# A change to a kernel

A Trainium2 kernel in raw Bass for eight cores. Each change is traced through the code before it is run; then its result is given, and at the end why.

## The inputs

From the reference program:

~~~python
D_MODEL = 1024
BATCH = 16
SEQ = 2048
DEPTH = 1
DEC_BATCH = 128
DEC_SEQ = 8
PAST_LEN = 16384
PAGE_SIZE = 128
N_HEADS = 8
QK_NOPE = 64
QK_ROPE = 32
QK_HEAD = QK_NOPE + QK_ROPE
V_HEAD = 64
Q_LORA = 384
KV_LORA = 256
ROPE_THETA = 10000.0
ATTN_SCALE = QK_HEAD ** -0.5
Q_BLOCK = 128
CONV_DIM = 512
CONV_WIDTH = 3
D_FF = int(math.ceil(8 * D_MODEL / 3 / 256)) * 256
ALPHA = (2.0 * DEPTH) ** 0.25
BETA = (8.0 * DEPTH) ** -0.25
LN_EPS = 1e-5
RMS_EPS = 1e-6
SPLITS = [Q_LORA, Q_LORA + KV_LORA, Q_LORA + KV_LORA + QK_ROPE, Q_LORA + KV_LORA + QK_ROPE + 3 * CONV_DIM]
N_IN = SPLITS[-1] + 2 * D_MODEL
def setup_inputs(seed: int = 0) -> dict:
    key = jax.random.key(seed)
    ks = jax.random.split(key, 32)
    n_pages = PAST_LEN // PAGE_SIZE
    n_pool = -(-5 * DEC_BATCH * n_pages // 4)
    L = DEPTH
    def nrm(k, shape, scale):
        return jax.random.normal(k, shape, jnp.float32) * scale
    page_table = jax.random.permutation(ks[5], n_pool)[:DEC_BATCH * n_pages].reshape(DEC_BATCH, n_pages).astype(jnp.int32)
    return {
        'x_prompt': nrm(ks[0], (BATCH, SEQ, D_MODEL), 1.0),
        'x_sample': nrm(ks[1], (DEC_BATCH, DEC_SEQ, D_MODEL), 1.0),
        'cache_kv_latent': nrm(ks[2], (L, n_pool, PAGE_SIZE, KV_LORA), 1.0),
        'cache_k_rope': nrm(ks[3], (L, n_pool, PAGE_SIZE, QK_ROPE), 1.0),
        'state_conv': nrm(ks[4], (L, DEC_BATCH, CONV_WIDTH - 1, CONV_DIM), 1.0),
        'page_table': page_table,
        'c_prompt': nrm(ks[6], (BATCH, D_MODEL), 1.0),
        'c_sample': nrm(ks[7], (DEC_BATCH, D_MODEL), 1.0),
        'w_ada': nrm(ks[8], (L, D_MODEL, 6 * D_MODEL), 0.5 * D_MODEL ** -0.5),
        'b_ada': nrm(ks[9], (L, 6 * D_MODEL), 0.01),
        'w_in': nrm(ks[10], (L, D_MODEL, N_IN), D_MODEL ** -0.5),
        'q_norm_g': 1.0 + nrm(ks[11], (L, Q_LORA), 0.01),
        'kv_norm_g': 1.0 + nrm(ks[12], (L, KV_LORA), 0.01),
        'w_uq': nrm(ks[13], (L, Q_LORA, N_HEADS * QK_HEAD), Q_LORA ** -0.5),
        'w_ukv': nrm(ks[14], (L, KV_LORA, N_HEADS, QK_NOPE + V_HEAD), KV_LORA ** -0.5),
        'w_oa': nrm(ks[15], (L, N_HEADS * V_HEAD, D_MODEL), BETA * (N_HEADS * V_HEAD) ** -0.5),
        'conv_w': nrm(ks[16], (L, CONV_WIDTH, CONV_DIM), CONV_WIDTH ** -0.5),
        'w_oc': nrm(ks[17], (L, CONV_DIM, D_MODEL), BETA * CONV_DIM ** -0.5),
        'w_o': nrm(ks[18], (L, D_MODEL, D_MODEL), BETA * D_MODEL ** -0.5),
        'ln1_g': 1.0 + nrm(ks[19], (L, D_MODEL), 0.01),
        'ln1_b': nrm(ks[20], (L, D_MODEL), 0.01),
        'w_ff1': nrm(ks[21], (L, D_MODEL, D_FF), D_MODEL ** -0.5),
        'w_ff3': nrm(ks[22], (L, D_MODEL, D_FF), D_MODEL ** -0.5),
        'w_ff2': nrm(ks[23], (L, D_FF, D_MODEL), BETA * D_FF ** -0.5),
        'ln2_g': 1.0 + nrm(ks[24], (L, D_MODEL), 0.01),
        'ln2_b': nrm(ks[25], (L, D_MODEL), 0.01),
    }
~~~

## The kernel

This version passes the check below. Parts that the changes do not touch are left out, as marked.

~~~python
import numpy as np
import ml_dtypes
from contextlib import ExitStack
import concourse.bass as bass
import concourse.mybir as mybir
from concourse.bass_utils import run_bass_kernel_spmd
F32 = mybir.dt.float32
BF16 = mybir.dt.bfloat16
I32 = mybir.dt.int32
AF = mybir.ActivationFunctionType
ALU = mybir.AluOpType
AX = mybir.AxisListType
D = 1024
NH = 8
# ... lines 15 to 19 left out
NIN = 4256
# ... lines 21 to 25 left out
PB, SB, T = 2, 16, 8
# ... lines 27 to 34 left out
NV = PB + SB
TS = 4
SW = 128 * TS
NFC = DFF // 128
NFG = NFC // 2
# ... lines 40 to 42 left out
NH2 = 3
NWR = 3
WNAMES = (("w_ada", D, 6 * D), ("w_in", D, NIN), ("w_uq", QL, NH * QKH), ("w_ukv", KVL, NH * 128), ("w_oa", NH * VH, D),
          ("w_oc", CD, D), ("w_o", D, D), ("w_ff1", D, DFF), ("w_ff3", D, DFF), ("w_ff2", DFF, D))
def build(SEQ, NPG, NPOOL):
    NST = SEQ // SW
    NS = PB * NST
# ... lines 50 to 65 left out
    wd = {n: din(n, [a, b]) for n, a, b in WNAMES}
    bada_d = din("b_ada", [1, 6 * D]); badaf_d = din("b_adaf", [128, 16])
# ... lines 68 to 77 left out
    cbT_d = dtmp("cbT_d", [NS + 1, 128, 4, SW], BF16)
    w13_d = dtmp("w13_d", [NFG, 128, 2, 8, 256], BF16); adap_d = dtmp("adap_d", [PB, 4 * D], F32); adas_d = dtmp("adas_d", [SB, T, 4 * D], F32)
    base = (nc.sbuf_base + 191) // 64 * 64
    mark = {"at": base}
    def sb(name, shape, dt=F32):
        off = mark["at"]
        n = 1
        for s in shape[1:]:
            n *= s
        mark["at"] = off + (n * (2 if dt == BF16 else 4) + 31) // 32 * 32
        assert mark["at"] <= nc.sbuf_usable_end, (name, mark["at"])
        return nc.alloc_sbuf_tensor_at("sb_" + name, list(shape), dt, offset=off)
    def sem(name):
        return es.enter_context(nc.semaphore(name))
# ... lines 92 to 127 left out
    w1_begin = mark["at"]
# ... lines 129 to 131 left out
    w_kv2 = sb("w_kv2", [128, 2, NH * 128], BF16)
    mark["at"] = kv_begin
    cb2 = sb("cb2", [128, 4, SW], BF16)
    assert mark["at"] <= w1_begin
    mark["at"] = c_end
    wada = sb("wada", [128, 8, 2 * D], BF16); cTf = sb("cTf", [128, 8, NV])
    assert mark["at"] <= c_end + NXB * TOK * LAT * 2 + 8192 + 1024 + 4096
    mark["at"] = w1_begin
    w_in1 = sb("w_in1", [128, 8, GATE0], BF16); w_uq = sb("w_uq", [128, 3, NH * QKH], BF16)
    hT = [sb(f"hT{i}", [128, 8, SW], BF16) for i in range(2)]; xr = [sb(f"xr{i}", [128, SW]) for i in range(NXR)]
    Z = sb("Z", [128, TS, CONV0])
    nb_begin = mark["at"]
    nb = sb("nb", [128, TS, KR0], BF16); nT = sb("nT", [128, 5, SW], BF16)
    krt = sb("krt", [128, TS, QKR]); krb = sb("krb", [128, TS, QKR], BF16)
    rt1 = [sb(f"rt1_{i}", [128, NH, QKR]) for i in range(2)]; rt2 = [sb(f"rt2_{i}", [128, NH, QKR]) for i in range(2)]
    qb = [sb(f"qb{i}", [128, NH, QKH], BF16) for i in range(2)]; qTp = sb("qTp", [QKH, NH, SW], BF16)
    ks_begin = mark["at"]
    Kst = sb("Kst", [QKN, NH, SW], BF16); krS = sb("krS", [QKR, 1, SW], BF16)
    vs_begin = mark["at"]
    Vst = sb("Vst", [128, NH, TS, VH + 1], BF16)
    u_begin = mark["at"]
    U = sb("U", [128, 4, 2 + SW])
    cg_begin = mark["at"]
    cg = [sb(f"cg{i}", [128, SW]) for i in range(2)]; cvt = [sb(f"cvt{i}", [128, SW]) for i in range(2)]; cbT = sb("cbT", [128, 4, SW], BF16)
    p_end = mark["at"]
    mark["at"] = vs_begin
    Us = sb("Us", [128, 4, SB, 2 + T])
    mark["at"] = nb_begin
    wukT = sb("wukT", [64, NH, KVL], BF16)
    mark["at"] = cg_begin
# ... lines 162 to 168 stand in the diff
    w_g = sb("w_g", [128, 8, 2 * D], BF16); w_oa = sb("w_oa", [128, 4, D], BF16); w_oc = sb("w_oc", [128, 4, D], BF16)
    tg_begin = mark["at"]
    TG = sb("TG", [128, 2, SW])
    mark["at"] = att_end
    wq = [sb(f"wq{i}", [128, 8, D], BF16) for i in range(2)]; badat = sb("badat", [NV, 4 * D])
    assert mark["at"] <= tg_begin
# ... lines 175 to 181 stand in the diff
    assert mark["at"] <= kv_begin - 1024
    mark["at"] = kv_begin
# ... lines 184 to 195 stand in the diff
    more_aT(att_end)
    mark["at"] = att_end
    w_f2 = sb("w_f2", [128, NFC, D], BF16); g2bc = sb("g2bc", [128, D])
    more_aT(nc.sbuf_usable_end)
    mark["at"] = b_begin
# ... lines 201 to 213 stand in the diff
    bank_out = [sem(f"bank_out{i}") for i in range(8)]
    ps_full = sem("ps_full")
    ring_at, small_at, small = [0], [0], [6, 7]
    n_full = [0]
# ... lines 218 to 229 left out
    def full(*k):
        return ps_full, filled_at[k]
    def freed(*k):
        return bank_out[bank_of[k]], freed_at[k]
    const_ld, c_ld, w1_ld, wada_ld, bada_ld = (sem(n) for n in ("const_ld", "c_ld", "w1_ld", "wada_ld", "bada_ld")); wq_ld = [sem("wq_ld0"), sem("wq_ld1")]
    ada_st = sem("ada_st"); c_silu = sem("c_silu"); adaf_rdy = sem("adaf_rdy")
    x_ld = [sem(f"x_ld{i}") for i in range(NXR)]
    hs_rdy, h_rdy, hT_st = sem("hs_rdy"), sem("h_rdy"), sem("hT_st")
    sq_rdy, sd_rdy, rinv_rdy, nb_rdy, ckv_rdy, lat_st = (sem(n) for n in ("sq_rdy", "sd_rdy", "rinv_rdy", "nb_rdy", "ckv_rdy", "lat_st"))
    krt_rdy, krb_rdy, kr_st = sem("krt_rdy"), sem("krb_rdy"), sem("kr_st")
    qnope_rdy, qr_rdy = sem("qnope_rdy"), sem("qr_rdy")
    cg_rdy, cb_st, cvo_st, us_ld, us_rdy, cvo_rdy = (sem(n) for n in ("cg_rdy", "cb_st", "cvo_st", "us_ld", "us_rdy", "cvo_rdy"))
    k_st, v_st, q_st, q_ld = sem("k_st"), sem("v_st"), sem("q_st"), [sem("q_ld0"), sem("q_ld1")]; k_ld = [sem(f"k_ld{i}") for i in range(NH)]; v_ld = [sem(f"v_ld{i}") for i in range(NH)]
    kv_ones, qrz_zero, qrz_act, qrz_dve, eps_rdy = sem("kv_ones"), sem("qrz_zero"), sem("qrz_act"), sem("qrz_dve"), sem("eps_rdy")
    nm_rdy, pv_done, o_rdy, oT_st = sem("nm_rdy"), sem("pv_done"), sem("o_rdy"), sem("oT_st")
# ... lines 245 to 251 stand in the diff
    g2_ld, ln2_ld, g1_ld = sem("g2_ld"), sem("ln2_ld"), sem("g1_ld")
    silu_rdy, mv2_rdy, lsd2_rdy, nmr2_rdy, xh2_rdy, y_rdy = (sem(n) for n in ("silu_rdy", "mv2_rdy", "lsd2_rdy", "nmr2_rdy", "xh2_rdy", "y_rdy"))
    y_st = [sem(f"y_st{i}") for i in range(NR)]; xr_ld = [sem(f"xr_ld{i}") for i in range(NR)]
    dve_step, act_step = sem("dve_step"), sem("act_step")
# ... lines 256 to 272 left out
    def chunks_of(si):
        return [(t, d) for t in range(TS) for d in range(si + 1)]
# ... lines 275 to 278 left out
    order = [b * NST + q for b in range(PB) for q in range(NST, 0, -1)]
    place = {p: i for i, p in enumerate(order)}
    heads = [(p, hh) for p in order for hh in range(NH)]
    blks = [(j, i) for j, (p, hh) in enumerate(heads) for i in range(len(blocks_of((p - 1) % NST)))]
    def last_block(j):
        return len(blocks_of((heads[j][0] - 1) % NST)) - 1
    blk_no = {ji: k for k, ji in enumerate(blks)}
    def pv_val(p, hh):
        j = place[p] * NH + hh
        return blk_no[j, last_block(j)] + 1
    def chunks_at(j, i):
        if j + 2 >= len(heads):
            return []
        cs, n = chunks_of((heads[j + 2][0] - 1) % NST), last_block(j) + 1
        return [(t, d) for c, (t, d) in enumerate(cs) if c * n // len(cs) == i]
# ... lines 294 to 297 left out
    def page_unit(i):
        return (i // (NU + 1)) * NU + i % (NU + 1) - 1
    def unit_of_page(n):
        return (n // NU) * (NU + 1) + n % NU + 1
# ... lines 302 to 308 stand in the diff
            y += 1
            while k < h0 + (h1 - h0) * y // n_yield:
                third(k)
                k += 1
        assert y == n_yield and k == h1, (y, n_yield)
    def group_a(a):
        return a // NST if a < NS else PB
    NROW = NS * TS + 1
    MERGES = [p - 1 for p in order] + [NS]
# ... lines 318 to 323 stand in the diff
        i = place[heads[blks[k][0]][0]]
        if i == 0:
            return []
        a, k0, k1 = MERGES[i - 1], step0[i] + (20 if i == 1 else 4), step0[i + 1]
# ... lines 328 to 332 left out
    def row_at(a, c):
        t = (c - 10) // 3
        return (a + 1) * TS + t if c >= 10 and c % 3 == 1 and t < TS and (a + 1) * TS + t < NROW else None
    def turned_after(a, t):
        return [n for n in ((a + 1) * TS + i for i in ((0, 1), (2,), (3,), ())[t]) if n < NROW]
    def w_use(a, g):
# ... lines 339 to 346 stand in the diff
    def pe_program(h):
        def open1(*k):
            if k[0] in SMALL:
# ... lines 350 to 375 left out
        def mm(o, lhs, rhs, KC):
            for kc in range(KC):
                m = h.matmul(o, lhs(kc), rhs(kc), start=kc == 0, stop=kc == KC - 1)
            return m
        def proj(p):
# ... lines 381 to 411 left out
            if p:
                yield
                h.wait_ge(*freed("nT", p, nt - 1))
# ... lines 415 to 434 left out
            else:
                h.wait_ge(*freed("nT", 0, 0))
# ... lines 437 to 457 left out
        def rowmax(j, t, d):
            p, hh = heads[j]
            if t == 0 and d == 0:
                if hh == 0:
                    h.wait_ge(q_ld[place[p] % 2], 16 * (place[p] // 2 + 1))
                if place[p] % NST == 0:
                    h.wait_ge(k_ld[hh], 16 * (place[p] // NST + 1))
# ... lines 465 to 472 left out
        def maxrow(j):
            h.wait_ge(nm_rdy, j + 1)
            open1("mr", j)
            o = bank_bf("mr", j)
            for t in range(TS):
                m = h.transpose(o[QKH:QKH + 2, t * 128:(t + 1) * 128], nm[j % 2][:, t, :], ident[:])
            filled(m)
        def scores(k):
# ... lines 481 to 485 left out
            if i == 0:
                h.wait_ge(*freed("mr", j))
            for kt, q0, off in blk:
                diag = kt >= k0
                w = SW - q0
                m = h.matmul(o[:, off:off + w], Kt[0:QKH + 2, hh, kt * 128:(kt + 1) * 128], qT[place[p] % 2][0:QKH + 2, hh, q0:SW], start=True, stop=not diag)
# ... lines 492 to 494 left out
        def values(k):
            j, i = blks[k]
            p, hh = heads[j]
            k0 = 4 * ((p - 1) % NST)
            if i == 0:
                h.wait_ge(v_ld[hh], 16 * (place[p] // NST + 1))
                if j:
                    h.wait_ge(o_rdy, j)
            h.wait_ge(*freed("st", k))
            for kt, q0, off in blocks_of((p - 1) % NST)[i]:
# ... lines 505 to 507 left out
            m.then_inc(pv_done, 1)
        def out_transposes(p):
            h.wait_ge(o_rdy, (place[p] + 1) * NH)
            open2("oT", p)
            o = dbl_bf("oT", p)
# ... lines 513 to 516 left out
        def gate_rows(i):
            h.wait_ge(wq_ld[i % 2], 16 * 8 * (i // 2 + 1))
            o = open2("at", i)
            for c in range(2):
# ... lines 521 to 533 stand in the diff
                    j, i = blks[k]
                    scores(k)
                    for t, d in chunks_at(j, i):
                        rowmax(j + 2, t, d)
                    if i == maxrow_at(j) and j + 1 < len(heads):
                        maxrow(j + 1)
# ... lines 540 to 545 left out
                if k >= 3 and blks[k - 3] == ((j3 := blks[k - 3][0]), last_block(j3)) and heads[j3][1] == NH - 1:
                    out_transposes(heads[j3][0])
                if k < len(blks):
                    yield
            out_transposes(order[-1])
        def sample_queries():
            h.wait_ge(*freed("qb", 0, 0))
            h.wait_ge(*freed("wuk", 1))
            for kc in range(2):
                o = open2("qa", kc)
                for hh in range(NH):
# ... lines 557 to 580 left out
        def sample_scores(i):
            pr, k = unit(i)
            if k == 0:
                if i == 0:
                    h.wait_ge(*freed("qa", 1))
                    h.wait_ge(qrz_act, 2)
                    h.wait_ge(qrz_dve, 2)
                    h.wait_ge(*freed("krT", 0))
# ... lines 589 to 597 left out
            for a in range(2):
                for kc in range(2):
                    h.wait_ge(*freed("xt", i, a, kc))
            h.wait_ge(*freed("xr", i))
# ... lines 602 to 611 left out
        def sample_weights(i):
            pr, k = unit(i)
            h.wait_ge(*freed("s", i))
# ... lines 615 to 619 left out
        def sample_values(i):
            pr, k = unit(i)
            o = open1("pv", i)
            h.wait_ge(*freed("pt", i))
# ... lines 624 to 636 left out
        def sample_out():
            h.wait_ge(*freed("ol", NPAIR - 1))
            h.wait_ge(wk_ld, 16 * 2)
            o = open1("of")
            for hh in range(NH):
                for kc in range(2):
                    m = h.matmul(o[(hh % 2) * 64:(hh % 2) * 64 + 64, (hh // 2) * 128:(hh // 2) * 128 + 128], w_kv2[:, kc, hh * 128 + QKN:(hh + 1) * 128], OLT[:, kc, hh, :],
                                 start=kc == 0, stop=kc == 1, skip_group_check=True)
            filled(m)
        def merge(a, mc, part):
# ... lines 647 to 653 stand in the diff
                o = open1("g", a, mc, part)
# ... lines 655 to 660 stand in the diff
                    h.wait_ge(*freed("oT", a + 1))
            o = open2("yy", a, mc)
            mm(o[:, 0:n], lambda kc: w_oa[:, kc, cc], lambda kc: oT[:, kc, 0:n], 4)
            filled(mm(o[:, 512:512 + n], lambda kc: w_oc[:, kc, cc], lambda kc: cb2[:, kc, 0:n], 4))
        def h2_transposes(n):
            h.wait_ge(h2_rdy, n + 1)
            open1("h2T", n)
            o = bank_bf("h2T", n)
            for j in range(8):
                m = h.transpose(o[:, j * 128:(j + 1) * 128], h2[n % NH2][:, j * 128:(j + 1) * 128], ident[:])
            filled(m)
        def out_row(n):
            a, t = rows_of(n)
            if n == 0:
                h.wait_ge(wo_ld, 16 * 8)
            if t == 0:
# ... lines 677 to 683 stand in the diff
            for t in range(tiles_a(a)):
                h.wait_ge(*freed("h2T", a * TS + t))
            for c in range(NFC):
                i, v = w_use(a, c // 2)
                if c % 2 == 0:
                    h.wait_ge(fw_ld[i], 16 * v)
                o = open2("ff", a, c)
                for f in range(2):
                    m = mm(o[:, f * 512:f * 512 + n], lambda kc: w_slot[i][:, f, kc, (c % 2) * 128:(c % 2) * 128 + 128], lambda kc: h2Tb[:, kc, 0:n], 8)
# ... lines 693 to 695 left out
        def ffn_down(a):
            if a == 0:
                h.wait_ge(f2_ld, 16 * 11)
            for t in range(tiles_a(a)):
                o = open2("f2", a, t)
                for c in range(2):
                    for k in range(NFC):
                        if t == 0 and c == 0:
                            h.wait_ge(*freed("ff", a, k))
                        m = h.matmul(o[:, c * 512:(c + 1) * 512], aT[k][:, t * 128:(t + 1) * 128], w_f2[:, k, c * 512:(c + 1) * 512], start=k == 0, stop=k == NFC - 1)
# ... lines 706 to 716 left out
        for kc in range(2):
# ... lines 718 to 722 left out
        for _ in proj(0):
# ... lines 724 to 758 left out
    def act_program(h):
# ... lines 760 to 764 left out
        def out(ins, *k):
            ins.then_inc(freed(*k)[0], 1)
            past.append(freed(*k))
        def after(n=2):
            if len(past) >= n:
                h.wait_ge(*past[-n])
        def modulate(p, kc):
            b = (p - 1) // NST
            c = 8 * p + kc
            if kc == 0:
                if p > 1:
                    h.wait_ge(*full("b", p - 2, 3))
                    h.wait_ge(hT_st, 16 * (p - 1))
# ... lines 778 to 781 left out
        def proj(p):
# ... lines 783 to 803 left out
            def gate(j):
                h.wait_ge(*full("cv", p, j))
                if j >= 2:
                    h.wait_ge(*freed("cv", p, j - 2))
                elif p:
                    h.wait_ge(*freed("cv", p - 1, j + 2))
# ... lines 810 to 831 left out
            if p:
# ... lines 833 to 835 left out
                h.wait_ge(k_st, 16 * 9 * (p - 1))
# ... lines 837 to 842 left out
                h.wait_ge(v_st, 16 * (p - 1))
# ... lines 844 to 849 left out
                yield
            for i, (what, t) in enumerate(second_half(nt)):
                if i in yields_at(nt):
                    yield
                    ahead()
                if what == "uq":
                    if t >= 2:
                        h.wait_ge(*full("qb", p, t - 2))
                    elif p:
# ... lines 859 to 863 left out
                elif what == "cv":
# ... lines 865 to 867 left out
            yield
        def maxrow(j):
            p, hh = heads[j]
            h.wait_ge(*full("mr", j))
            if place[p] > 1 and hh == 0:
                h.wait_ge(pv_done, pv_val(order[place[p] - 2], NH - 1))
# ... lines 874 to 880 stand in the diff
                blk = blocks_of((heads[j][0] - 1) % NST)[i]
                w = 1024 if len(blk) > 1 else 256
                h.wait_ge(*full("st", k))
                if k >= 3:
                    h.wait_ge(pv_done, k - 2)
                after()
                src = dbl("st", k) if len(blk) > 1 else bank("st", k)
                out(h.activation(out=PTb[k % 3][:, 0:w], in_=src[:, 0:w], func=AF.Exp, scale=SCALE), "st", k)
                if i == maxrow_at(j) and j + 1 < len(heads):
                    maxrow(j + 1)
                for part in parts_at(k):
                    merge(*part)
                yield
# ... lines 894 to 927 left out
        for _ in proj(0):
            pass
        h.wait_ge(qrz_zero, 1)
        h.wait_ge(*freed("qb", 0, 0))
# ... lines 932 to 934 left out
        for kc in range(8):
# ... lines 936 to 956 left out
        def h2_out(n):
            t = n % TS
            h.wait_ge(*full("h2T", n))
# ... lines 960 to 980 left out
        for a in range(NS + 2):
            nt = tiles_a(a - 1) if a else 0
            for c in range(NFC):
# ... lines 984 to 987 left out
                if a <= NS:
                    n = 128 * tiles_a(a)
                    h.wait_ge(*full("ff", a, c))
                    if c >= 2:
                        h.wait_ge(*freed("ff", a, c - 2))
                    elif a:
                        h.wait_ge(*freed("ff", a - 1, NFC - 2 + c))
# ... lines 995 to 1006 left out
    def dve_program(h):
# ... lines 1008 to 1012 left out
        def out(ins, *k):
            ins.then_inc(freed(*k)[0], 1)
            past.append(freed(*k))
        def after(n=2):
# ... lines 1017 to 1026 left out
        def proj(p):
# ... lines 1028 to 1030 left out
            for t in range(nt):
                if p and t == 0:
                    h.wait_ge(nb_rdy, tile0(p))
                    h.wait_ge(lat_st, 16 * p)
# ... lines 1035 to 1045 left out
            if p:
                h.wait_ge(kr_st, 16 * p)
# ... lines 1048 to 1081 left out
            if p:
                yield
                h.wait_ge(k_st, 16 * 9 * (p - 1))
# ... lines 1085 to 1125 left out
            def conv_out(j):
                if p and j == 0:
                    h.wait_ge(cb_st, 16 * p)
# ... lines 1129 to 1131 left out
            for i, (what, t) in enumerate(second_half(nt)):
# ... lines 1133 to 1138 left out
                elif what == "qb":
                    h.wait_ge(*full("qb", p, t))
                    if p > 1 and t == 0:
                        h.wait_ge(q_st, 16 * (p - 1))
# ... lines 1143 to 1152 left out
                if what == "cv" and (p == 0 or (p - 1) % NST == NST - 1):
                    if p > NST:
                        h.wait_ge(cvo_st, 16 * ((p - 1) // NST + 1))
# ... lines 1156 to 1169 left out
        def maxrow(j):
            if j >= 2:
                h.wait_ge(*full("mr", j - 2))
            m, x, g = nmx[j % 2], mx[j % 2], nm[j % 2]
            si = (heads[j][0] - 1) % NST
            if si >= 1:
                after(1)
                up(h.tensor_reduce(out=m[:, :], in_=x[:, :, 0:si + 1], axis=AX.X, op=ALU.max, negate=True))
            after(1)
            up(copy(g[:, :, 0], m[:, :]))
            after(1)
            up(h.tensor_tensor(out=g[:, :, 1], in0=m[:, :], in1=g[:, :, 0], op=ALU.subtract), nm_rdy)
        def normalise_head(j):
            p, hh = heads[j]
            a = acc[:, 0:TS * 65].rearrange("p (t e) -> p t e", e=65)
            h.wait_ge(pv_done, pv_val(p, hh))
            after()
            up(h.reciprocal(out=rl[hh % 2][:], in_=a[:, :, 64:65]))
            if place[p] and hh == 0:
                h.wait_ge(*full("oT", order[place[p] - 1]))
            after(1)
            up(mul(O[:, :, hh * VH:(hh + 1) * VH], a[:, :, 0:VH], rl[hh % 2][:].to_broadcast([128, TS, VH])), o_rdy)
        def out_copy(p):
            h.wait_ge(*full("oT", p))
            if place[p]:
                h.wait_ge(*full("yy", order[place[p] - 1] - 1, 7))
# ... lines 1196 to 1208 stand in the diff
                    for t, d in chunks_at(j, i):
                        rowmax(j + 2, t, d)
                    if i == last_block(j) and j + 2 < len(heads):
                        maxrow(j + 2)
# ... lines 1213 to 1216 left out
                if k >= 3 and blks[k - 3] == ((j3 := blks[k - 3][0]), last_block(j3)) and heads[j3][1] == NH - 1:
                    out_copy(heads[j3][0])
                if k >= 2 and blks[k - 2] == ((j2 := blks[k - 2][0]), last_block(j2)):
                    normalise_head(j2)
                if k < len(blks):
                    yield
            out_copy(order[-1])
        def gate_rows(i):
            h.wait_ge(*full("at", i))
            if i == 0:
                h.wait_ge(bada_ld, 16)
# ... lines 1228 to 1230 left out
            src, b = dbl("at", i)[0:NV], badat[:, i * D:(i + 1) * D]
            if i == 2:
                out(h.scalar_tensor_tensor(out=adst[:], in0=src, scalar=1.0, in1=b, op0=ALU.add, op1=ALU.add), "at", i)
            else:
                out(add(adst[:], src, b), "at", i)
        def merge(a, mc, part):
# ... lines 1237 to 1240 left out
            h.wait_ge(*freed("g", a, mc, 0))
            h.wait_ge(*freed("g", a, mc, 1))
# ... lines 1243 to 1246 left out
            if c >= 2:
                h.wait_ge(mT_st[c % 2], 16 * (c // 2))
# ... lines 1249 to 1324 left out
        for kc in range(2):
# ... lines 1326 to 1329 left out
        for kc in range(8):
# ... lines 1331 to 1337 left out
        for _ in proj(0):
# ... lines 1339 to 1343 left out
        for kc in range(2):
# ... lines 1345 to 1386 left out
        def residual(n):
            r = R[n % NR]
            h.wait_ge(h2_rdy, n + 1)
# ... lines 1390 to 1408 left out
        for mc in range(8):
            for part in range(3):
                merge(LAST, mc, part)
            if mc == 0:
                h.wait_ge(*full("of"))
# ... lines 1414 to 1425 left out
        for i in range(2):
            h.wait_ge(mT_st[i], 16 * (m_no(NS, 7) // 2))
# ... lines 1428 to 1458 left out
    def pool_program(h):
# ... lines 1460 to 1464 left out
        for kc in range(8):
            h.dma_start(out=wada[:, kc, :], in_=wd["w_ada"][kc * 128:(kc + 1) * 128, 0:2 * D]).then_inc(wada_ld, 16)
        for kc in range(8):
            h.dma_start(out=w_in1[:, kc, :], in_=wd["w_in"][kc * 128:(kc + 1) * 128, 0:GATE0]).then_inc(w1_ld, 16)
        for kc in range(3):
            h.dma_start(out=w_uq[:, kc, :], in_=wd["w_uq"][kc * 128:(kc + 1) * 128, :]).then_inc(w1_ld, 16)
        for kc in range(2):
            h.dma_start(out=w_kv[:, kc, :], in_=wd["w_ukv"][kc * 128:(kc + 1) * 128, :]).then_inc(w1_ld, 16)
# ... lines 1473 to 1476 left out
        weights = [(w_g, kc, wd["w_in"][kc * 128:(kc + 1) * 128, GATE0:NIN]) for kc in range(8)]
        weights += [(w, kc, wd[n][kc * 128:(kc + 1) * 128, :]) for w, n in ((w_oa, "w_oa"), (w_oc, "w_oc")) for kc in range(4)]
        def weight_load():
            w, kc, src = weights.pop(0)
            h.dma_start(out=w[:, kc, :], in_=src).then_inc(wg_ld, 16)
        casts = [(g, i) for g in range(NFG) for i in range(2)]
        def cast():
            g, i = casts.pop(0)
            src = wd["w_ff3" if i else "w_ff1"]
            h.dma_start(out=w13_d[g, :, i], in_=src.rearrange("(k p) n -> p k n", p=128)[:, :, g * 256:(g + 1) * 256]).then_inc(w13_st, 16)
        n_first = page_unit(H_PROJ // 3) + 3
        for n in range(NPU):
            pr, g = n // NU, n % NU
            j = n - n_first
            if j == 0:
                h.wait_ge(*freed("qb", NS, TS - 1))
                h.wait_ge(*freed("b", NS, 3))
                h.wait_ge(cb_st, 16 * (NS + 1))
                h.wait_ge(k_st, 16 * 9 * NS)
# ... lines 1496 to 1514 stand in the diff
            for a in range(2):
                m = 2 * n + a
                if m >= NXB:
# ... lines 1518 to 1523 stand in the diff
            cast()
# ... lines 1525 to 1535 stand in the diff
            if s is pool_step:
                n_step[0] += 1
                h.wait_ge(pool_step, n_step[0])
        h.wait_ge(ln1_ld, 32)
        for n in range(NROW):
            a, t = rows_of(n)
            if t == 0 and (a == 0 or group_a(a) != group_a(a - 1)):
                h.wait_ge(ada_ld, 32 * (group_a(a) + 1))
                step(h.tensor_tensor(out=ptmp[:], in0=G2[:], in1=ln1[:, 1, :], op=ALU.mult))
                step(h.tensor_tensor(out=B2[:], in0=B2[:], in1=ptmp[:], op=ALU.add))
                step(h.tensor_tensor(out=G2[:], in0=G2[:], in1=ln1[:, 0, :], op=ALU.mult))
            h.wait_ge(xh_rdy, n + 1)
            if n:
                h.wait_ge(h2_rdy, n)
            step(h.tensor_tensor(out=ptmp[:], in0=R[n % NR][:], in1=G2[:], op=ALU.mult))
            if n >= NH2:
                h.wait_ge(*full("h2T", n - NH2))
            step(h.tensor_tensor(out=h2[n % NH2][:], in0=ptmp[:], in1=B2[:], op=ALU.add), h2_rdy)
# ... lines 1554 to 1559 stand in the diff
        for o, i in ((ident[:], ident_d), (maskc[:], maskc_d), (maskt[:], maskt_d), (mnew[:], mnew_d), (qgbc[:], qg_d.partition_broadcast(128)),
                     (gkbc[:, 0:KVL], kvg_d.partition_broadcast(128)), (convw[:], convw_d), (ropep[:], ropep_d), (ropes[:], ropes_d), (badaf[:], badaf_d), (ptT[0:NPG, :], pt_d)):
            h.dma_start(out=o, in_=i).then_inc(const_ld, 16)
        def x_load(p):
            for kc in range(8):
# ... lines 1565 to 1567 left out
                if p:
                    src = xpT[kc * 128:(kc + 1) * 128, (p - 1) * SW:p * SW]
# ... lines 1570 to 1574 left out
        for p in range(NS + 1):
            nt, n, b = tiles(p), 128 * tiles(p), (p - 1) // NST
            r0 = (p - 1) * SW
            h.wait_ge(*hs(p, 7))
            h.dma_start(out=hT_d[spill(p), :, :, 0:n], in_=hT[p % 2][:, :, 0:n]).then_inc(hT_st, 16)
# ... lines 1580 to 1582 left out
            h.dma_start(out=krp[r0:r0 + n, :].rearrange("(t q) l -> q t l", q=128) if p else krs.rearrange("(t q) l -> q t l", q=128), in_=krt[:, 0:nt, :]).then_inc(kr_st, 16)
            h.wait_ge(ckv_rdy, tile0(p) + nt)
            h.dma_start(out=latp[r0:r0 + n, :].rearrange("(t q) l -> q t l", q=128) if p else lats.rearrange("(t q) l -> q t l", q=128), in_=Z[:, 0:nt, QL:KR0]).then_inc(lat_st, 16)
            if p:
                pos = ((p - 1) % NST) * SW
                h.wait_ge(*freed("K", p, 0))
                h.wait_ge(*freed("K", p, 1))
                h.dma_start(out=K_d[b, 0:QKN, :, pos:pos + SW], in_=Kst[:]).then_inc(k_st, 16)
                h.wait_ge(*freed("V", p, TS - 1))
                h.dma_start(out=V_d[b, :, :, pos // 128 * 65:(pos // 128 + TS) * 65], in_=Vst[:].rearrange("p h t e -> p h (t e)")).then_inc(v_st, 16)
                h.wait_ge(*freed("krT", p))
                for hh in range(NH):
                    h.dma_start(out=K_d[b, QKN:QKH, hh, pos:pos + SW], in_=krS[:, 0, :]).then_inc(k_st, 16)
            if p == 0 or (p - 1) % NST == NST - 1:
                h.wait_ge(cvo_rdy, (p - 1) // NST + 2 if p else 1)
                h.dma_start(out=convp[b] if p else convs, in_=cpo[:] if p else cso[:]).then_inc(cvo_st, 16)
            h.wait_ge(*freed("b", p, 3))
            h.dma_start(out=cbT_d[spill(p), :, :, 0:n], in_=cbT[:, :, 0:n]).then_inc(cb_st, 16)
# ... lines 1601 to 1607 stand in the diff
                h.wait_ge(pv_done, pv_val(order[i - 2], NH - 1))
            h.dma_start(out=qT[i % 2][0:QKH], in_=qT_d[order[i] - 1]).then_inc(q_ld[i % 2], 16)
        def k_load(b, hh):
            h.dma_start(out=Kt[0:QKH, hh, :], in_=K_d[b, :, hh, :]).then_inc(k_ld[hh], 16)
        def v_load(b, hh):
            h.dma_start(out=V[:, hh].rearrange("p t e -> p (t e)"), in_=V_d[b, :, hh, :]).then_inc(v_ld[hh], 16)
        def merge_load(a):
            n = 128 * tiles_a(a)
            i = MERGES.index(a)
# ... lines 1617 to 1623 stand in the diff
        def merge_store(a, mc):
            n = 128 * tiles_a(a)
            c = m_no(a, mc) - 1
            h.wait_ge(m_rdy, c + 1)
            h.dma_start(out=mT_d[a, :, mc, 0:n], in_=mTc[c % 2][:, 0:n]).then_inc(mT_st[c % 2], 16)
        def merge_done(a, mc):
            merge_store(a, mc)
            if mc == 7 and a != NS:
                merge_load(MERGES[MERGES.index(a) + 1])
        def ada_rows(g, c):
            return adap_d[g:g + 1, c * D:(c + 1) * D].partition_broadcast(128) if g < PB else adas_d[:, :, c * D:(c + 1) * D].rearrange("s t d -> (s t) d")
        def ada_store(i):
            h.wait_ge(*freed("at", i))
            h.dma_start(out=adap_d[:, i * D:(i + 1) * D], in_=adst[0:PB, :]).then_inc(ada_st, 16)
# ... lines 1638 to 1650 stand in the diff
                ada_store(ADA_AT[k - 2])
            if k:
                for a, mc, part in parts_at(k - 1):
                    if part == 2:
                        merge_done(a, mc)
            if k >= 3 and blks[k - 3] == ((j := blks[k - 3][0]), last_block(j)):
                p, hh = heads[j]
                if place[p] % NST == NST - 1 and p != order[-1]:
                    h.wait_ge(pv_done, pv_val(p, hh))
                    k_load(place[p] // NST + 1, hh)
                    v_load(place[p] // NST + 1, hh)
                if hh == NH - 1 and place[p] + 2 < NS:
                    q_load(place[p] + 2)
        for a, mc, part in parts_at(len(blks) - 1):
            if part == 2:
                merge_done(a, mc)
        def x_rows(t_, a, t):
            return t_[a * SW + t * 128:a * SW + (t + 1) * 128, :]
        def gate_row_load(g):
            h.dma_start(out=g1bc[:], in_=ada_rows(g, 0)).then_inc(g1_ld, 16)
        def rows_load(g):
            for o, c in ((B2, 1), (G2, 2)):
                h.dma_start(out=o[:], in_=ada_rows(g, c)).then_inc(ada_ld, 16)
        def out_load(a):
            n = 128 * tiles_a(a)
            for c in range(m_no(a, 6) - 1, m_no(a, 7)):
                h.wait_ge(mT_st[c % 2], 16 * (c // 2 + 1))
            if a:
                h.wait_ge(*full("wo", a * TS - 1))
            h.dma_start(out=mT[:, :, 0:n], in_=mT_d[a, :, :, 0:n]).then_inc(mT_ld, 16)
# ... lines 1681 to 1686 left out
            h.dma_start(out=x_rows(yp, a, t) if a < NS else ys, in_=R[n % NR][:]).then_inc(y_st[n % NR], 16)
        def w_load(a, g):
            i, v = w_use(a, g)
            h.dma_start(out=w_slot[i][:], in_=w13_d[g]).then_inc(fw_ld[i], 16)
# ... lines 1691 to 1701 stand in the diff
            row_load(n)
# ... lines 1703 to 1711 stand in the diff
            row_load(n)
        out_load(1)
        h.dma_start(out=g2bc[:], in_=ada_rows(0, 3)).then_inc(g2_ld, 16)
        for i in range(2):
            h.dma_start(out=ln2[i][:], in_=lnd[2 + i].partition_broadcast(128)).then_inc(ln2_ld, 16)
        for a in range(NS + 2):
            nprev = tiles_a(a - 1) if a else 0
            new = 0 < a <= NS and group_a(a) != group_a(a - 1)
            for c in range(NFC):
# ... lines 1721 to 1723 left out
                g = c // 2 + NWR
                if c % 2 and a < NS:
                    h.wait_ge(*full("ff", a, c))
                    w_load(a + g // NFG, g % NFG)
# ... lines 1728 to 1733 stand in the diff
                if c % 2 == 0 and 4 <= c < 4 + 2 * nprev:
                    n = (a - 1) * TS + (c - 4) // 2
                    if n + NR < NROW:
                        h.wait_ge(y_st[n % NR], 16 * (n // NR + 1))
                        row_load(n + NR)
            if a + 2 <= NS:
                out_load(a + 2)
                if group_a(a + 2) != group_a(a + 1):
                    h.wait_ge(mv_rdy, (a + 2) * TS)
                    gate_row_load(group_a(a + 2))
                    h.wait_ge(h2_rdy, (a + 2) * TS)
# ... lines 1745 to 1757 stand in the diff
        @block.tensor
        def _(h):
            pe_program(h)
        @block.scalar
        def _(h):
            act_program(h)
        @block.vector
        def _(h):
            dve_program(h)
        @block.gpsimd
        def _(h):
            pool_program(h)
        @block.sync
        def _(h):
# ... lines 1772 to 1780 left out
def run(inputs, SEQ, NPG, NPOOL, PAST):
    key = (SEQ, NPG, NPOOL)
    if key not in _CACHE:
        _CACHE[key] = build(SEQ, NPG, NPOOL)
# ... lines 1785 to 1831 left out
def kernel(**inputs):
    SEQ = inputs["x_prompt"].shape[1]
# ... lines 1834 to 1836 left out
~~~

## The check

Each version is built for the chip and then run in the instruction-level simulator with its race detector on. The run must end, and the outputs must be finite and agree with the reference within bounds. A version can fail by a data race, a semaphore race, a deadlock, NaN or inf, wrong values, a read of memory that it has not written, or a refusal by the build. The simulator fills memory that was never written with NaN and refuses most reads of bytes that still belong to an earlier tile.

## Change 1, to the kernel above

~~~diff
--- before.py
+++ after.py
@@ -162,7 +162,12 @@
     junk = [sb(f"junk{i}", [128, SW], BF16) for i in range(2)]
     mark["at"] = w1_begin
     Kt = sb("Kt", [QKH + 2, NH, SEQ], BF16); V = sb("V", [128, NH, NTS, VH + 1], BF16)
-    mark["at"] = max(mark["at"], w1_begin + 49408)
+    k_end = mark["at"]
+    w_o = []
+    for kc in range(8):
+        mark["at"] = w1_begin + kc * SEQ * 2 + SEQ
+        w_o.append(sb(f"w_o{kc}", [128, D], BF16))
+    mark["at"] = max(k_end, w1_begin + 49408)
     qT = [sb(f"qT{i}", [QKH + 2, NH, SW], BF16) for i in range(2)]
     PTb = [sb(f"PTb{i}", [128, 2 * SW], BF16) for i in range(3)]; O = sb("O", [128, TS, NH * VH], BF16); oT = sb("oT", [128, 4, SW], BF16)
     att_end = mark["at"]
@@ -175,7 +180,8 @@
     mark["at"] = tg_begin
     adst = sb("adst", [NV, D])
     mark["at"] = c_end
-    w_o = sb("w_o", [128, 8, D], BF16)
+    g1bc = sb("g1bc", [128, D]); g_begin = mark["at"]; G2 = sb("G2", [128, D]); B2 = sb("B2", [128, D]); tmp = sb("tmp", [128, D])
+    m_at = mark["at"]
     mT = sb("mT", [128, 8, SW], BF16)
     r_begin = mark["at"]
     R = [sb(f"R{i}", [128, D]) for i in range(NR)]; ptmp = sb("ptmp", [128, D])
@@ -184,12 +190,24 @@
     ln2 = [sb("ln2g", [128, D])]
     assert mark["at"] <= w1_begin
     mark["at"] = w1_begin
-    tmp = sb("tmp", [128, D]); h2 = [sb(f"h2_{i}", [128, D], BF16) for i in range(NH2)]
-    g1bc = sb("g1bc", [128, D]); g_begin = mark["at"]; G2 = sb("G2", [128, D]); B2 = sb("B2", [128, D]); ln1 = sb("ln1", [128, 2, D])
-    h2Tb = sb("h2Tb", [128, 8, SW], BF16); w_fs = [sb(f"w_fs{i}", [128, 2, 8, 256], BF16) for i in range(NWR)]; SIL = [sb(f"SIL{i}", [128, SW]) for i in range(2)]
-    assert mark["at"] <= att_end - 8192
+    holes = [w1_begin + kc * SEQ * 2 for kc in range(8)]
+    def hole(i, name, dt):
+        mark["at"] = holes[i]
+        t = sb(name, [128, D] if dt == BF16 else [128, SW], dt)
+        assert mark["at"] <= holes[i] + SEQ
+        return t
+    h2 = [hole(i, f"h2_{i}", BF16) for i in range(NH2)]
+    SIL = [hole(NH2 + i, f"SIL{i}", F32) for i in range(2)]
+    aT = [None] * 6
+    for i in range(3):
+        mark["at"] = holes[NH2 + 2 + i]
+        aT[2 * i], aT[2 * i + 1] = sb(f"aT{2 * i}", [128, SW], BF16), sb(f"aT{2 * i + 1}", [128, SW], BF16)
+        assert mark["at"] <= holes[NH2 + 2 + i] + SEQ
+    mark["at"] = w1_begin + NH * SEQ * 2
+    ln1 = sb("ln1", [128, 2, D])
+    h2Tb = sb("h2Tb", [128, 8, SW], BF16); w_fs = [sb(f"w_fs{i}", [128, 2, 8, 256], BF16) for i in range(NWR)]
+    assert mark["at"] <= att_end - 4096
     ln2 += [sb("ln2b", [128, D])]
-    aT = []
     def more_aT(end):
         while len(aT) < NFC and mark["at"] + 2 * SW <= end:
             aT.append(sb(f"aT{len(aT)}", [128, SW], BF16))
@@ -201,13 +219,15 @@
     more_aT(c_end)
     assert len(aT) == NFC
     mark["at"] = c_end
-    w_fo = [sb(f"w_fo{i}", [128, 2, 8, 256], BF16) for i in range(2)]
-    w_fm = sb("w_fm", [128, 2, 8, 256], BF16)
+    mark["at"] = g_begin
+    w_fo = [sb("w_fg", [128, 2, 8, 256], BF16)]
+    mark["at"] = m_at
+    w_fo.append(sb("w_fm", [128, 2, 8, 256], BF16))
     mark["at"] = r_begin + 4 * D
-    w_fr = sb("w_fr", [128, 2, 8, 256], BF16)
-    mark["at"] = g_begin
-    w_fg = sb("w_fg", [128, 2, 8, 256], BF16)
-    w_slot = w_fs + w_fo + [w_fm, w_fr, w_fg]
+    w_fo.append(sb("w_fr", [128, 2, 8, 256], BF16))
+    mark["at"] = w1_begin
+    w_fo.append(sb("w_fk", [128, 2, 8, 256], BF16))
+    w_slot = w_fs + w_fo
     pair = [es.enter_context(nc.psum_tensor(f"ps_pair{i}", [128, 1024], F32)) for i in range(3)]
     one = [es.enter_context(nc.psum_tensor(f"ps_one{i}", [128, 512], F32)) for i in range(2)]
     acc = one[1]
@@ -245,7 +265,7 @@
     xb_ld = [sem(f"xb_ld{i}") for i in range(NXB)]
     s_negm, s_corr, s_ol = sem("s_negm"), sem("s_corr"), sem("s_ol")
     wg_ld, wk_ld, v_ones, wo_ld, ln1_ld, ada_ld = (sem(n) for n in ("wg_ld", "wk_ld", "v_ones", "wo_ld", "ln1_ld", "ada_ld"))
-    hc_ld, oT_ld, mT_st, mT_ld = sem("hc_ld"), sem("oT_ld"), [sem("mT_st0"), sem("mT_st1")], sem("mT_ld")
+    hc_ld, cc_ld, oT_ld, mT_st, mT_ld = sem("hc_ld"), sem("cc_ld"), sem("oT_ld"), [sem("mT_st0"), sem("mT_st1")], sem("mT_ld")
     m_rdy, mv_rdy, lsd_rdy, nmr_rdy, xh_rdy = (sem(n) for n in ("m_rdy", "mv_rdy", "lsd_rdy", "nmr_rdy", "xh_rdy"))
     h2_rdy, pool_step, gb_rdy = sem("h2_rdy"), sem("pool_step"), sem("gb_rdy")
     w13_st = sem("w13_st"); fw_ld = [sem(f"fw_ld{i}") for i in range(len(w_slot))]; f2_ld = sem("f2_ld")
@@ -302,7 +322,8 @@
     N_THIRD = 3 * NUNIT
     H_PROJ = 3 * (NUNIT * 60 // 136)
     Y_PROJ = 19 * NS
-    Y_ATT = 6 + len(blks)
+    Y_PRE = 16
+    Y_ATT = Y_PRE + len(blks)
     def weave(steps, third, h0, h1, n_yield):
         y, k = 0, h0
         for _ in steps:
@@ -318,6 +339,7 @@
     LAST = MERGES[NS - 1]
     step0 = [blk_no[i * NH, 0] for i in range(NS)] + [len(blks)]
     ADA_AT = {20: 0, 28: 1, 44: 2, 52: 3}
+    QUARTER_AT = (0, 1, 2, 3, 6, 7, 8, 9)
     def m_no(a, mc):
         return 8 * MERGES.index(a) + mc + 1
     def parts_at(k):
@@ -339,8 +361,8 @@
         if a < NS or g < 3:
             k = NFG * a + g
             return k % NWR, k // NWR + 1
-        if g < 7 or g == NFG - 1:
-            return NWR + min(g - 3, 4), 1
+        if g < 7:
+            return NWR + g - 3, 1
         k = NFG * a + g - 4
         return k % NWR, k // NWR + 1
     SMALL = ("krT", "qb", "mr", "xr", "pt", "pv", "ol", "h2T")
@@ -521,13 +543,14 @@
                 m = mm(o[0:NV, c * 512:(c + 1) * 512], lambda kc: cTs[:, kc, :], lambda kc: wq[i % 2][:, kc, c * 512:(c + 1) * 512], 8)
             filled(m)
         def attention():
-            for _ in range(4):
+            for _ in range(8):
                 yield
             h.wait_ge(kv_ones, 16)
             for j in range(2):
-                for t, d in chunks_of((order[0] - 1) % NST):
+                for i, (t, d) in enumerate(chunks_of((order[0] - 1) % NST)):
                     rowmax(j, t, d)
-                yield
+                    if i % 4 == 3:
+                        yield
             maxrow(0)
             for k in range(len(blks) + 2):
                 if k < len(blks):
@@ -647,7 +670,7 @@
             n = 128 * tiles_a(a)
             cc = slice(mc * 128, (mc + 1) * 128)
             if mc == 0 and part == 0:
-                h.wait_ge(hc_ld, 32 * (MERGES.index(a) + 1))
+                h.wait_ge(hc_ld, 16 * (MERGES.index(a) + 1))
                 if a == MERGES[0]:
                     h.wait_ge(wg_ld, 16 * 16)
             if part < 2:
@@ -655,6 +678,7 @@
                 filled(mm(o[:, 0:n], lambda kc: w_g[:, kc, part * D + mc * 128:part * D + (mc + 1) * 128], lambda kc: hT2[:, kc, 0:n], 8))
                 return
             if mc == 0:
+                h.wait_ge(cc_ld, 16 * (MERGES.index(a) + 1))
                 if a == NS:
                     h.wait_ge(oT_ld, 16)
                 else:
@@ -677,7 +701,7 @@
                 h.wait_ge(mT_ld, 16 * (a + 1))
             o = open2("wo", n)
             for c in range(2):
-                m = mm(o[:, c * 512:(c + 1) * 512], lambda kc: mT[:, kc, t * 128:(t + 1) * 128], lambda kc: w_o[:, kc, c * 512:(c + 1) * 512], 8)
+                m = mm(o[:, c * 512:(c + 1) * 512], lambda kc: mT[:, kc, t * 128:(t + 1) * 128], lambda kc: w_o[kc][:, c * 512:(c + 1) * 512], 8)
             filled(m)
         def ffn_up(a):
             n = 128 * tiles_a(a)
@@ -874,7 +898,7 @@
             after()
             out(h.copy(out=qT[place[p] % 2][QKH:QKH + 2, hh, :], in_=bank_bf("mr", j)[QKH:QKH + 2, 0:SW]), "mr", j)
         def attention():
-            for _ in range(6):
+            for _ in range(Y_PRE):
                 yield
             maxrow(0)
             for k, (j, i) in enumerate(blks):
@@ -1196,13 +1220,15 @@
             after()
             out(copy(oT[:].rearrange("p c (t q) -> p t c q", q=128), dbl_bf("oT", p).rearrange("p (t c q) -> p t c q", c=4, q=128)), "oT", p)
         def attention():
-            for _ in range(4):
+            for _ in range(8):
                 yield
             for j in range(2):
-                for t, d in chunks_of((order[0] - 1) % NST):
+                for i, (t, d) in enumerate(chunks_of((order[0] - 1) % NST)):
                     rowmax(j, t, d)
-                maxrow(j)
-                yield
+                    if i == 15:
+                        maxrow(j)
+                    if i % 4 == 3:
+                        yield
             for k in range(len(blks) + 2):
                 if k < len(blks):
                     j, i = blks[k]
@@ -1496,19 +1522,6 @@
                 h.wait_ge(v_st, 16 * NS)
                 h.wait_ge(q_st, 16 * NS)
                 h.wait_ge(cvo_st, 16 * (PB + 1))
-            if j in (0, 1, 5, 7):
-                i = (0, 1, 5, 7).index(j)
-                if i >= 2:
-                    h.wait_ge(*full("at", i - 2))
-                for kc in range(8):
-                    h.dma_start(out=wq[i % 2][:, kc, :], in_=wd["w_ada"][kc * 128:(kc + 1) * 128, (2 + i) * D:(3 + i) * D]).then_inc(wq_ld[i % 2], 16)
-            elif j >= 12 and weights:
-                if j == 12:
-                    h.wait_ge(*freed("at", 3))
-                for _ in range(4):
-                    weight_load()
-            elif j >= 12 and casts:
-                cast()
             if 2 * n == NXB:
                 h.wait_ge(cvo_st, 16)
                 h.memset(Vst[:, :, :, VH:VH + 1], 1.0).then_inc(v_ones, 1)
@@ -1518,6 +1531,19 @@
                     h.wait_ge(*full("pv", unit_of_page((m - NXB) // 2)))
                 h.indirect_dma_start(out=Xb[m % NXB][:, :], out_offset=None, in_=pool_d[g][:, :],
                                      in_offset=bass.IndirectOffsetOnAxis(ap=ptT[0:NPG, 2 * pr + a:2 * pr + a + 1], axis=0)).then_inc(xb_ld[m % NXB], 16)
+            if j in QUARTER_AT:
+                i, half = QUARTER_AT.index(j) // 2, QUARTER_AT.index(j) % 2
+                if i >= 2 and half == 0:
+                    h.wait_ge(*full("at", i - 2))
+                for kc in range(4 * half, 4 * half + 4):
+                    h.dma_start(out=wq[i % 2][:, kc, :], in_=wd["w_ada"][kc * 128:(kc + 1) * 128, (2 + i) * D:(3 + i) * D]).then_inc(wq_ld[i % 2], 16)
+            elif j >= 12 and weights:
+                if j == 12:
+                    h.wait_ge(*freed("at", 3))
+                for _ in range(min(3, len(weights))):
+                    weight_load()
+            elif j >= 12 and casts:
+                cast()
         while weights:
             weight_load()
         while casts:
@@ -1525,11 +1551,9 @@
         h.wait_ge(*full("pv", unit_of_page(NPU - 3)))
         for kc in range(2):
             h.dma_start(out=w_kv2[:, kc, :], in_=wd["w_ukv"][kc * 128:(kc + 1) * 128, :]).then_inc(wk_ld, 16)
-        h.wait_ge(o_rdy, NS * NH)
-        h.wait_ge(*full("oT", order[-1]))
-        h.wait_ge(*freed("of"))
+        h.wait_ge(pv_done, pv_val(order[NS - 3], NH - 1))
         for kc in range(8):
-            h.dma_start(out=w_o[:, kc, :], in_=wd["w_o"][kc * 128:(kc + 1) * 128, :]).then_inc(wo_ld, 16)
+            h.dma_start(out=w_o[kc][:], in_=wd["w_o"][kc * 128:(kc + 1) * 128, :]).then_inc(wo_ld, 16)
         n_step = [0]
         def step(ins, s=pool_step):
             ins.then_inc(s, 1)
@@ -1554,6 +1578,7 @@
             if n == TS - 1:
                 h.wait_ge(*full("yy", NS, 7))
                 for k in range(11):
+                    h.wait_ge(*full("ff", 0, k))
                     h.dma_start(out=w_f2[:, 2 * k:2 * k + 2, :], in_=wd["w_ff2"].rearrange("(k p) n -> p k n", p=128)[:, 2 * k:2 * k + 2, :]).then_inc(f2_ld, 16)
     def sp_program(h):
         h.dma_start(out=cTf[:], in_=cT_d).then_inc(c_ld, 16)
@@ -1601,7 +1626,7 @@
             if p:
                 h.wait_ge(*freed("qb", p, TS - 1))
                 h.dma_start(out=qT_d[p - 1], in_=qTp[:]).then_inc(q_st, 16)
-        for st, v in ((hT_st, NS + 1), (lat_st, NS + 1), (kr_st, NS + 1), (cb_st, NS + 1), (cvo_st, PB + 1), (q_st, NS), (k_st, 9 * NS), (v_st, NS)):
+        for st, v in ((hT_st, NS + 1), (lat_st, NS + 1), (kr_st, NS + 1), (q_st, NS - 1), (k_st, 9 * (NS - 1)), (v_st, NS - 1)):
             h.wait_ge(st, 16 * v)
         def q_load(i):
             if i > 1:
@@ -1617,7 +1642,7 @@
             if i:
                 h.wait_ge(*full("yy", MERGES[i - 1], 7))
             h.dma_start(out=hT2[:, :, 0:n], in_=hT_d[a, :, :, 0:n]).then_inc(hc_ld, 16)
-            h.dma_start(out=cb2[:, :, 0:n], in_=cbT_d[a, :, :, 0:n]).then_inc(hc_ld, 16)
+            h.dma_start(out=cb2[:, :, 0:n], in_=cbT_d[a, :, :, 0:n]).then_inc(cc_ld, 16)
             if a == NS:
                 h.wait_ge(oT_st, 16)
                 h.dma_start(out=oT[:, :, 0:n], in_=oT_d).then_inc(oT_ld, 16)
@@ -1638,13 +1663,15 @@
             h.dma_start(out=adas_d[:, :, i * D:(i + 1) * D], in_=adst[PB:NV, :].unsqueeze(1).to_broadcast([SB, T, D])).then_inc(ada_st, 16)
         h.dma_start(out=Kt[QKH:QKH + 2].rearrange("p h k -> p (h k)"), in_=ones_d).then_inc(kv_ones, 16)
         q_load(0)
-        h.dma_start(out=badat[:], in_=bada_d[:, 2 * D:6 * D].partition_broadcast(NV)).then_inc(bada_ld, 16)
         k_load(0, 0)
         for hh in range(NH):
             if hh + 1 < NH:
                 k_load(0, hh + 1)
             v_load(0, hh)
         q_load(1)
+        for st, v in ((cb_st, NS + 1), (cvo_st, PB + 1), (q_st, NS), (k_st, 9 * NS), (v_st, NS)):
+            h.wait_ge(st, 16 * v)
+        h.dma_start(out=badat[:], in_=bada_d[:, 2 * D:6 * D].partition_broadcast(NV)).then_inc(bada_ld, 16)
         merge_load(MERGES[0])
         for k in range(len(blks)):
             if k - 2 in ADA_AT:
@@ -1691,11 +1718,15 @@
         h.wait_ge(o_rdy, NS * NH)
         for i in range(2):
             h.dma_start(out=ln1[:, i, :], in_=lnd[i].partition_broadcast(128)).then_inc(ln1_ld, 16)
-        gate_row_load(0)
-        rows_load(0)
+        h.wait_ge(*full("oT", order[-1]))
+        h.wait_ge(w13_st, 16 * 2 * NFG)
+        for g in range(NWR):
+            w_load(0, g)
         merge_store(LAST, 0)
         h.wait_ge(*freed("of"))
         h.dma_start(out=oT_d, in_=oTs[:]).then_inc(oT_st, 16)
+        gate_row_load(0)
+        rows_load(0)
         out_load(0)
         h.wait_ge(oT_st, 16)
         for n in range(TS):
@@ -1703,9 +1734,6 @@
         for mc in range(1, 8):
             merge_store(LAST, mc)
         merge_load(NS)
-        h.wait_ge(w13_st, 16 * 2 * NFG)
-        for g in range(NWR):
-            w_load(0, g)
         for mc in range(8):
             merge_store(NS, mc)
         for n in range(TS, NR):
@@ -1728,6 +1756,9 @@
                 if c % 2 and a == NS and g + 4 < NFG - 1:
                     h.wait_ge(*full("ff", a, c))
                     w_load(a, g + 4)
+                if c == 15 and a == NS:
+                    h.wait_ge(*full("ff", a, c))
+                    w_load(a, NFG - 1)
                 if c % 2 == 1 and 3 <= c < 3 + 2 * nprev:
                     n = (a - 1) * TS + (c - 3) // 2
                     y_store(n)
@@ -1745,13 +1776,14 @@
                     rows_load(group_a(a + 2))
             if a == NS - 1:
                 h.wait_ge(*full("wo", NROW - 1))
-                for g in (3, 4, 5):
-                    w_load(NS, g)
+                h.wait_ge(h2_rdy, NROW)
+                w_load(NS, 3)
+                w_load(NS, 4)
                 for n in ((NS - 2) * TS + 1, (NS - 2) * TS + 2):
                     h.wait_ge(y_st[n % NR], 16 * (n // NR + 1))
+                w_load(NS, 5)
+                h.wait_ge(*full("h2T", NROW - 1))
                 w_load(NS, 6)
-                h.wait_ge(h2_rdy, NROW)
-                w_load(NS, NFG - 1)
         for i in range(NR):
             h.wait_ge(y_st[i], 16 * ((NROW - i + NR - 1) // NR))
     with nc.Block() as block:
~~~

### Trace

1. The hunks, in order.
 - SBUF map: eight `w_o{kc}` go into the upper halves of the `Kt` heads. `g1bc, G2, B2, tmp` take the old `w_o` span at `c_end`. `h2`, `SIL` and `aT[0..5]` go into the lower halves. `ln1, h2Tb, w_fs` start at `w1_begin + NH*SEQ*2`.
 - FFN slots: `w_fg, w_fm, w_fr, w_fk`, seven in all.
 - `cc_ld` is added, `Y_ATT` changes, and `QUARTER_AT` and `w_use` change.
 - PE, ACT and DVE attention preludes are re-spaced.
 - `hc_ld` waits are halved, and `w_o[kc]` is indexed per tile.
 - Pool: the page gather precedes the weight loads, `w_o` loads after a `pv_done` wait, and `w_f2` chunks wait on `full("ff",0,k)`.
 - SP: some store waits move below the first attention loads, `w_fs` loads earlier, and the tail loads are reordered.

2. Map in bytes from `w1_begin`. `Kt` is 8*2048*2 = 32768 and `V` is 8*16*65*2 = 16640, so `k_end` is 49408, equal to the constant. `qT` reaches 65792, `PTb` 71936, `O` 76032 and `oT` 80128 = `att_end`. `ln1` (8192), `h2Tb` (8192) and `w_fs` (24576) run from 32768 to 73728, below the asserted 76032. `ln2b` ends at 77824, and two more `aT` fit before 80128. The old map ended `SIL` at 67584 and `ln2b` at 71680, leaving eight `aT`. The new one has six in holes plus two, so the total and `len(aT) == NFC` are unchanged. Each hole is 2048 bytes and takes a 2048-byte `h2` or `SIL`, or two 1024-byte `aT`.

3. `w_o{kc}` covers keys 1024..2047 of head kc. Does attention still read them? `order` is [4,3,2,1,8,7,6,5], and Pool waits `pv_val(order[5], 7)`, p=7. The remaining p=6 has si=1 (keys below 1024) and p=5 has si=0. Row maxima use d in `range(si+1)`, at most 512*2 keys. PE runs in order, so p=7 scores precede its last `pv_done`. Batch 1's `k_ld` was waited for at place 4. The overwrite touches dead bytes only.

4. `g1bc, G2, B2, tmp` total 16384 bytes, exactly the old `w_o`. The old load waited for `o_rdy`, `full("oT", order[-1])` and `freed("of")`. SP now passes those same three before `gate_row_load(0)`. `tmp` is DVE's; its drawn location frees under the same conditions, since row 0 follows `wo`, after `sample_out` on PE. `mT` does not move.

5. `w_fs` reaches into `O` but stops at 73728, below `oT` at 76032. Its load follows `full("oT", order[-1])`, when scores, values and the reads of `O` are complete. `merge(LAST)` and `merge(NS)` still use `oT`. `ln2b` overlaps `oT`, but its DMA comes after `merge_store(NS, 7)`, hence after `yy(NS,7)`. `ln1` lies in `V`, and its load follows `o_rdy` 64, after all values.

6. Could SP's earlier `w13_st` wait lock? Pool's 22 casts precede its `pv_done` wait and need no later SP step. With NUNIT 136 and NPU 128 (inferred from the ratio `60 // 136`), `n_first` is 59. The 16 weights go at j=12..17 as 3,3,3,3,3,1, then casts start at j=18, well before j=68.

7. Weave counts. `chunks_of(3)` has 16 entries, so four yields per j. PE gives 8+8 = 16, DVE 16, ACT `Y_PRE` 16. DVE calls `maxrow(j)` at i==15. The final assertion holds, and the thirds keep the same positions on the three engines.

8. Gate weights: can Pool's wait starve the pages PE needs? With 8,6,4,2 blocks per head `len(blks)` is 320 (the packing is inferred), so Y_ATT is 336. At block 20, 228*36//336 = 24 thirds are issued, through unit 67, page 63. Pool waits on `at` 0 at n=65, after gathering page 65. At block 52, 46 thirds reach unit 75, page 70; Pool waits at n=71 after gathering 71. Each `wq_ld` value needs both quarters: j=0,1 for gate 0 and j=6,7 for gate 2. At block 84, 67 thirds reach unit 82, while the last weights go at n=76. The exact lookahead of `third` is left out, but one unit of lead is covered.

9. SP's relaxed waits: is `q_st >= 16*7` ambiguous with eight stores? DVE waits `q_st, 16 * (p - 1)` before refilling `qTp`, so store 8 is issued after seven have landed. `k_st` and `v_st` have the same guard. The early loads read `qT_d[3]`, `qT_d[2]` and batch 0 of K and V, all from p≤4. Destinations end with `qT`, below `att_end`; even with no `xr` counted, `qTp` starts 85248 bytes in, and `Kst`, `Vst`, `cbT` lie higher. `hT_st`, `lat_st`, `kr_st` remain in front. The place of `cpo` and `cso` is left out. Full waits precede `badat` and `merge_load`.

10. `hc_ld` and `cc_ld` each rise 16 per merge, and the next load follows `full("yy", ..., 7)`. PE waits for `cc_ld` before `cb2` is read, at mc 0 part 2. No count is shared by two loads in flight.

11. `full("ff",0,k)` for k up to 10 blocks Pool at n=3. The `h2` step for row 3 came first, so `h2T` 0..3 can run. `row_at` first gives row 4 at c=10, and its transposes follow in `ffn_down`. PE's up-projection 10 needs no `h2` row 4. `ffn_down(0)` needs `f2_ld` only after all 22. The cycle does not close.

12. Tail slots. k=88,89,90 use slots 1,2,0. g=7..10 give k=91..94, slots 1,2,0,1, values 31,31,32,32. Loads 7,8,9 follow ff 1,3,5; load 10 follows ff 15, after group 7 on slot 1. `w_fg` overwrites `G2, B2` after `h2_rdy` NROW, and `w_fm` overwrites `mT` after the last `wo`. `w_fr` follows both `y_st` waits. `w_fk` covers `h2_0, w_o0, h2_1, w_o1` after the last `wo` and `full("h2T", 32)`. That transpose follows `f2(7,0)`, which waits for nothing SP has yet to issue.

13. The riskiest new access is `w_o` written into `Kt` under running attention. `h.wait_ge(pv_done, pv_val(order[NS - 3], NH - 1))` closes it. What remains is hidden placement (`cpo`) and lookahead; no printed line fails. The forecast is a pass.

Verdict before the run: it passes the check (chance of passing: 82 in 100).

### Result

The version passed the check. It also gave the right result on a Trainium2 chip.

## Why change 1 passed

A near version failed with a data race:

~~~text
RaceCondition: Single-core race (core 0)
WRITE(sb_w_fs2_206) without proper synchronization with prior op READ(sb_O_166) which is PE instruction #19002, but this WRITE is only synchronized with PE instructions through #18996. The current op is SDMA packets on HWDGE queue of SP (qSPDynamicHW) engines 0,1,2,3,4,5,6,7,8,9,10,11,12,13,14,15 (#338 on engine 0).
Prior Instruction I-24301 :  PE Matmult out=[dt.bfloat16@ps_pair0_set+640:[[2048, 128], [1, 128]]] in=[dt.bfloat16@sb_ident_43_set:[[128, 128], [1, 128]], dt.bfloat16@sb_O_166_set+640:[[2048, 128], [1, 128]]] start_tensor_calc=True stop_tensor_calc=True is_transpose=True tile_size=(128, 128) tile_position=(0, 0) 
[cut]
~~~

From that version to this one:

~~~diff
--- before.py
+++ after.py
@@ -1719,4 +1719,5 @@
         for i in range(2):
             h.dma_start(out=ln1[:, i, :], in_=lnd[i].partition_broadcast(128)).then_inc(ln1_ld, 16)
+        h.wait_ge(*full("oT", order[-1]))
         h.wait_ge(w13_st, 16 * 2 * NFG)
         for g in range(NWR):
~~~

The easiest place to break is the third `w_fs` tile. Counted from `w1_begin`, it now runs from 65536 to 73728, while `O` runs from 71936 to 76032, so 1792 bytes overlap. The earlier map ended `w_fs` at 63488, clear of `O`.

`out_transposes(order[-1])` on PE reads `O` only after `o_rdy` has reached `NS * NH`. An SP wait on `o_rdy` therefore proves that `O` was written, not that PE has finished reading it. This version adds `h.wait_ge(*full("oT", order[-1]))` before `w_load(0, g)`. That count marks the end of the last transposes.

The near version lacks only this line. Its message names a DMA write of `sb_w_fs2_206` against PE transpose #19002, which reads `sb_O_166_set+640`, with PE synchronized only through #18996. Element 640 is byte 1280 of `O`, inside the overlap.

The rule comes from the code and the message: a DMA that overwrites a reused buffer which another engine's compute instructions read must wait for the last of those reads. The `w13_st` wait counts Pool's weight casts, and none of those casts waits for the last transposes of `O`.

The simulator shows the race. The near version was not run on a chip. The version with the line passed both the check and the chip.

The trace in hindsight. The forecast was right. Step 5 decided it: `w_fs` "reaches into `O`", and the wait on `full("oT", order[-1])` comes after the reads of `O`. That is the pair in the near version's message. Steps 6 and 8 rested on an inferred unit count, block packing and lookahead. Step 9 left the place of `cpo` and `cso` open, and step 12 used a left-out order of row transposes. The passing run shows no race, deadlock or wrong value from these in this build, but does not confirm the inferred figures. The trace named no fault.

To carry over. When a prefetch is moved earlier into memory that is being reused, compute the byte overlap and check that the wait covers the last reader of those bytes, here the transposes of `O`, and not just their writer's semaphore.
